# SwiGLU hidden dimension re-tiled into 126-row tiles, with new group sizes and zero-padded FFN weight layouts

A Trainium2 kernel in Tile, reviewed for correctness before it was run.

## The reference

~~~python
import jax, jax.numpy as jnp
from jax import lax
import numpy as np
D_MODEL = 2048
BATCH = 1
SEQ = 512
DEPTH = 1
CTX_LEN = 256
GRID_W = 64
D_MIX = D_MODEL
GLA_HEADS = 4
GLA_DK = 128
GLA_DV = 256
GLA_KW = GLA_HEADS * GLA_DK
GLA_VW = GLA_HEADS * GLA_DV
GATE_RANK = 16
GATE_NORM = 16.0
CHUNK = 64
CONV_W = D_MIX - GLA_VW
CONV_K = 3
FFN_HIDDEN = -(-8 * D_MODEL // (3 * 256)) * 256
IN_COLS = 2 * GLA_KW + 2 * GLA_VW + 2 * GATE_RANK + 3 * CONV_W
EPS = 1e-6
kernel_name = "hymba_style_gla_shortconv_flow_block"
def rmsnorm(x, g):
    x32 = x.astype(jnp.float32)
    y = x32 * lax.rsqrt(jnp.mean(x32 * x32, axis=-1, keepdims=True) + EPS)
    return y.astype(x.dtype) * g
def modulate(h, shift, scale):
    return h * (1.0 + scale) + shift
def split_proj(p):
    sizes = [GLA_KW, GLA_KW, GLA_VW, GLA_VW, GATE_RANK, GATE_RANK, CONV_W, CONV_W, CONV_W]
    idx = np.cumsum(sizes)[:-1].tolist()
    return jnp.split(p, idx, axis=-1)
def gla_chunked(q, k, v, log_a, s0):
    b_, n, h, _ = q.shape
    dv = v.shape[-1]
    nc = n // CHUNK
    def blk(t):
        return t.reshape(b_, nc, CHUNK, h, t.shape[-1]).transpose(0, 3, 1, 2, 4)
    q, k, v, log_a = blk(q), blk(k), blk(v), blk(log_a)
    cum = jnp.cumsum(log_a, axis=3)
    last = cum[:, :, :, -1:, :]
    q_e = q * jnp.exp(cum)
    k_e = k * jnp.exp(-cum)
    tri = jnp.tril(jnp.ones((CHUNK, CHUNK), dtype=bool))
    scores = jnp.where(tri, jnp.einsum('bhnid,bhnjd->bhnij', q_e, k_e), 0.0)
    o_intra = jnp.einsum('bhnij,bhnjv->bhniv', scores, v)
    ds = jnp.einsum('bhnjd,bhnjv->bhndv', k * jnp.exp(last - cum), v)
    decay = jnp.exp(last[:, :, :, 0, :])
    def step(s, inp):
        d, u = inp
        return d[..., None] * s + u, s
    s_final, s_prev = lax.scan(step, s0, (jnp.moveaxis(decay, 2, 0), jnp.moveaxis(ds, 2, 0)))
    s_prev = jnp.moveaxis(s_prev, 0, 2)
    o = o_intra + jnp.einsum('bhnid,bhndv->bhniv', q_e, s_prev)
    return o.transpose(0, 2, 3, 1, 4).reshape(b_, n, h, dv), s_final
def gla_bidir(q, k, v, la_f, la_b, s0_f, s0_b):
    o_f, s_f = gla_chunked(q, k, v, la_f, s0_f)
    flip = lambda t: jnp.flip(t, axis=1)
    o_b, s_b = gla_chunked(flip(q), flip(k), flip(v), flip(la_b), s0_b)
    return o_f + flip(o_b), s_f, s_b
def gla_inputs(q, k, v, lf, lb, w_gf, b_gf, w_gb, b_gb):
    b_, n = q.shape[:2]
    heads = lambda t, d: t.reshape(b_, n, GLA_HEADS, d).astype(jnp.float32)
    qh = heads(q, GLA_DK) * (GLA_DK ** -0.5)
    kh = heads(k, GLA_DK)
    vh = heads(v, GLA_DV)
    la_f = heads(jax.nn.log_sigmoid((lf @ w_gf + b_gf).astype(jnp.float32)) / GATE_NORM, GLA_DK)
    la_b = heads(jax.nn.log_sigmoid((lb @ w_gb + b_gb).astype(jnp.float32)) / GATE_NORM, GLA_DK)
    return qh, kh, vh, la_f, la_b
def conv_grid(u, w):
    b_, n, ch = u.shape
    rows = n // GRID_W
    gp = jnp.pad(u.reshape(b_, rows, GRID_W, ch), ((0, 0), (0, 0), (CONV_K // 2, CONV_K // 2), (0, 0)))
    y = sum(w[j] * gp[:, :, j:j + GRID_W] for j in range(CONV_K))
    return y.reshape(b_, n, ch)
def conv_seq(u, w):
    n = u.shape[1]
    up = jnp.pad(u, ((0, 0), (CONV_K // 2, CONV_K // 2), (0, 0)))
    return sum(w[j] * up[:, j:j + n] for j in range(CONV_K))
def mix_output(o_gla, g, cb, cc, cx, conv_fn, conv_w, gla_g, w_out):
    b_, n = g.shape[:2]
    o32 = o_gla * lax.rsqrt(jnp.mean(o_gla * o_gla, axis=-1, keepdims=True) + EPS)
    o = (o32.astype(g.dtype) * gla_g).reshape(b_, n, GLA_VW) * jax.nn.silu(g)
    y_conv = cb * conv_fn(cc * cx, conv_w)
    return jnp.concatenate([o, y_conv], axis=-1) @ w_out
def swiglu(h, wg, wu, wd):
    return (jax.nn.silu(h @ wg) * (h @ wu)) @ wd
def setup_inputs(seed: int = 0) -> dict:
    key = jax.random.key(seed)
    ks = jax.random.split(key, 24)
    nrm = lambda k, shape, s: jax.random.normal(k, shape, jnp.float32) * s
    D, L = D_MODEL, DEPTH
    return {
        "x": nrm(ks[0], (BATCH, SEQ, D), 1.0),
        "c": nrm(ks[1], (BATCH, D), 1.0),
        "ctx": nrm(ks[2], (BATCH, CTX_LEN, D), 1.0),
        "c_ctx": nrm(ks[3], (D,), 1.0),
        "w_mod": nrm(ks[4], (L, D, 6 * D), 0.5 * D ** -0.5),
        "b_mod": nrm(ks[5], (L, 6 * D), 0.01),
        "norm1_g": 1.0 + nrm(ks[6], (L, D), 0.05),
        "norm2_g": 1.0 + nrm(ks[7], (L, D), 0.05),
        "w_in": nrm(ks[8], (L, D, IN_COLS), D ** -0.5),
        "w_gate_f": nrm(ks[9], (L, GATE_RANK, GLA_KW), GATE_RANK ** -0.5),
        "b_gate_f": nrm(ks[10], (L, GLA_KW), 0.1),
        "w_gate_b": nrm(ks[11], (L, GATE_RANK, GLA_KW), GATE_RANK ** -0.5),
        "b_gate_b": nrm(ks[12], (L, GLA_KW), 0.1),
        "gla_norm_g": 1.0 + nrm(ks[13], (L, GLA_DV), 0.05),
        "conv_w": nrm(ks[14], (L, CONV_K, CONV_W), CONV_K ** -0.5),
        "w_out": nrm(ks[15], (L, D_MIX, D), D_MIX ** -0.5),
        "w_ffn_gate": nrm(ks[16], (L, D, FFN_HIDDEN), D ** -0.5),
        "w_ffn_up": nrm(ks[17], (L, D, FFN_HIDDEN), D ** -0.5),
        "w_ffn_down": nrm(ks[18], (L, FFN_HIDDEN, D), FFN_HIDDEN ** -0.5),
        "final_g": 1.0 + nrm(ks[19], (D,), 0.05),
    }
def reference(x, c, ctx, c_ctx, w_mod, b_mod, norm1_g, norm2_g, w_in, w_gate_f, b_gate_f,
              w_gate_b, b_gate_b, gla_norm_g, conv_w, w_out, w_ffn_gate, w_ffn_up, w_ffn_down,
              final_g):
    b_ = x.shape[0]
    for i in range(DEPTH):
        mx = jax.nn.silu(c) @ w_mod[i] + b_mod[i]
        mc = jax.nn.silu(c_ctx) @ w_mod[i] + b_mod[i]
        sh1, sc1, gt1, sh2, sc2, gt2 = [t[:, None, :] for t in jnp.split(mx, 6, axis=-1)]
        sh1c, sc1c, gt1c, sh2c, sc2c, gt2c = jnp.split(mc, 6, axis=-1)
        hc = modulate(rmsnorm(ctx, norm1_g[i]), sh1c, sc1c)
        qc, kc, vc, gc, lfc, lbc, cbc, ccc, cxc = split_proj(hc @ w_in[i])
        qh, kh, vh, la_f, la_b = gla_inputs(qc, kc, vc, lfc, lbc, w_gate_f[i], b_gate_f[i],
                                             w_gate_b[i], b_gate_b[i])
        s0 = jnp.zeros((b_, GLA_HEADS, GLA_DK, GLA_DV), jnp.float32)
        o_c, s_f, s_b = gla_bidir(qh, kh, vh, la_f, la_b, s0, s0)
        hx = modulate(rmsnorm(x, norm1_g[i]), sh1, sc1)
        q, k, v, g, lf, lb, cb, cc, cx = split_proj(hx @ w_in[i])
        qh, kh, vh, la_f, la_b = gla_inputs(q, k, v, lf, lb, w_gate_f[i], b_gate_f[i],
                                             w_gate_b[i], b_gate_b[i])
        o_x, _, _ = gla_bidir(qh, kh, vh, la_f, la_b, s_f, s_b)
        mix = mix_output(o_x, g, cb, cc, cx, conv_grid, conv_w[i], gla_norm_g[i], w_out[i])
        x_next = x + gt1 * mix
        h2 = modulate(rmsnorm(x_next, norm2_g[i]), sh2, sc2)
        x_next = x_next + gt2 * swiglu(h2, w_ffn_gate[i], w_ffn_up[i], w_ffn_down[i])
        if i < DEPTH - 1:
            mix_c = mix_output(o_c, gc, cbc, ccc, cxc, conv_seq, conv_w[i], gla_norm_g[i], w_out[i])
            ctx = ctx + gt1c * mix_c
            h2c = modulate(rmsnorm(ctx, norm2_g[i]), sh2c, sc2c)
            ctx = ctx + gt2c * swiglu(h2c, w_ffn_gate[i], w_ffn_up[i], w_ffn_down[i])
        x = x_next
    return rmsnorm(x, final_g)
_drawn_inputs = setup_inputs
def setup_inputs(seed=0):
    import zlib
    import numpy as np
    out = dict(_drawn_inputs(seed))
    spreads = {}
    factors = {'ctx': 3.25,
     'c_ctx': 4.959,
     'b_mod': 3.826,
     'norm2_g': 3.762,
     'w_gate_f': 3.641,
     'b_gate_f': 8.0,
     'w_gate_b': 3.18,
     'b_gate_b': 8.0,
     'gla_norm_g': 7.403}
    for name, (base, spread) in spreads.items():
        noise = np.random.default_rng([zlib.crc32(name.encode()), seed]).standard_normal(out[name].shape)
        drawn = base * np.exp(spread * noise) if base else spread * noise
        out[name] = __import__('jax').numpy.asarray(drawn.astype(out[name].dtype))
    for name, factor in factors.items():
        out[name] = (out[name] * factor).astype(out[name].dtype)
    return out
~~~

## The kernel before

This version passed the check below.

~~~python
from contextlib import ExitStack
import concourse.bass as bass
import concourse.tile as tile
from concourse import mybir
from concourse._compat import with_exitstack
F32 = mybir.dt.float32
F32R = mybir.dt.float32r
U8 = mybir.dt.uint8
AF = mybir.ActivationFunctionType
ALU = mybir.AluOpType
P = 128
D = 2048
KD = D // P
SEQ = 512
CTX = 256
NX = SEQ // P
NCT = CTX // P
HEADS = 4
DK = 128
DV = 256
CHUNK = 64
NCH = SEQ // CHUNK
GRID_W = 64
CONV_T = 8
FFN = 5632
HT = FFN // P
EPS = 1e-6
GATE_NORM = 16.0
QSCALE = DK ** -0.5
C_G1, C_G2, C_FG, C_BMOD, C_GLA, C_CONV = 0, 16, 32, 48, 144, 146
NCOLS = 170
B_ID, B_TRIF, B_TRIB, B_SUFF, B_SUFB, B_MF, B_MB, B_ONE, B_ONE16, B_SELX, B_SELC = range(11)
NBLK = 11
S_SEL, S_QUAD = 0, 2
NSM = 34
@with_exitstack
def tile_hybrid_block(
    ctx: ExitStack,
    tc: tile.TileContext,
    xT, cT, ccol, crow, cst, sm, cols, gates,
    wsc, wsh, wm2, wk, wv, wl, wq, wg, wc, wo, wfg, wfu, wfd,
    out,
):
    nc = tc.nc
    ALL = slice(None)
    cpool = ctx.enter_context(tc.tile_pool(name="cpool", bufs=1))
    wpool = ctx.enter_context(tc.tile_pool(name="wpool", bufs=1))
    xpool = ctx.enter_context(tc.tile_pool(name="xpool", bufs=24))
    pspool = ctx.enter_context(tc.tile_pool(name="pspool", bufs=1, space=bass.MemoryType.PSUM))
    def big(dtype=F32):
        return xpool.tile([P, SEQ], dtype, tag="t", name="big")
    def bank(name="bank"):
        return pspool.tile([P, 512], F32, tag="g", name=name, bufs=5)
    def abank(name="abank"):
        return pspool.tile([P, 512], F32, tag="a", name=name, bufs=3)
    def banks6():
        return [abank("acc6") for _ in range(3)] + [bank("acc6") for _ in range(3)]
    def mm(o, l, r, start, stop):
        nc.tensor.matmul(o, l, r, start=start, stop=stop, skip_group_check=True)
    def mm3(o, l, r, start, stop):
        mm(o, l[1], r[0], start, False)
        mm(o, l[0], r[1], False, False)
        mm(o, l[0], r[0], False, stop)
    def sl(pair, *idx):
        return pair[0][idx], pair[1][idx]
    def split(hi, lo, src, eng=None):
        nc.scalar.copy(hi, src)
        (eng or nc.vector).tensor_tensor(lo, src, hi, op=ALU.subtract)
    def split_scaled(hi, lo, src, scale):
        nc.scalar.activation(hi, src, AF.Copy, scale=scale)
        nc.vector.scalar_tensor_tensor(lo, src, scale, hi.bitcast(F32), op0=ALU.mult, op1=ALU.subtract)
    def split_shifted(hi, lo, src, shift):
        nc.scalar.activation(hi, src, AF.Identity, bias=shift)
        nc.vector.scalar_tensor_tensor(lo, src, shift, hi.bitcast(F32), op0=ALU.add, op1=ALU.subtract)
    def load_raw(src):
        n = src.shape[-1]
        r = wpool.tile([P, 1024], F32, tag="raw", name="raw", bufs=4)
        nc.sync.dma_start(r[:, :n], src)
        return r[:, :n]
    def load_w(src, k, eng=None):
        r = load_raw(src)
        n = r.shape[-1]
        hi = wpool.tile([P, 1024], F32R, tag="whi", name="whi", bufs=3)
        lo = wpool.tile([P, 1024], F32R, tag="wlo", name="wlo", bufs=3)
        split(hi[:, :n], lo[:, :n], r, eng)
        return (hi[:, :n].rearrange("p (k n) -> p k n", k=k),
                lo[:, :n].rearrange("p (k n) -> p k n", k=k))
    def tok(t, tt):
        return t[:, tt * P : tt * P + P]
    def col(i):
        return colt[:, i : i + 1]
    def rsqrt_of_sum(pool, s, scale, n):
        ms = pool.tile([P, n], F32, tag="rs_m", name="rs_m", bufs=2)
        t = pool.tile([P, n], F32, tag="rs_t", name="rs_t", bufs=2)
        r = pool.tile([P, n], F32, tag="rs_r", name="rs_r", bufs=2)
        nc.vector.tensor_scalar(ms, s, scale, EPS, op0=ALU.mult, op1=ALU.add)
        nc.scalar.activation(t, ms, AF.Sqrt)
        nc.vector.reciprocal(r, t)
        nc.vector.tensor_tensor(t, r, r, op=ALU.mult)
        nc.vector.tensor_tensor(t, t, ms, op=ALU.mult)
        nc.vector.tensor_scalar(t, t, -0.5, 1.5, op0=ALU.mult, op1=ALU.add)
        nc.vector.tensor_tensor(r, r, t, op=ALU.mult)
        return r
    def row_bcast(ps, pool, r):
        for tt in range(r.shape[-1]):
            dg = pool.tile([P, P], F32, tag="rb_d", name="rb_d", bufs=2)
            nc.vector.tensor_scalar(dg, ident, r[:, tt : tt + 1], None, op0=ALU.mult)
            mm(tok(ps, tt), ones, dg, tt == 0, True)
    cstt = cpool.tile([P, NBLK, P], F32, name="cstt")
    smt = cpool.tile([P, NSM], F32, name="smt")
    colt = cpool.tile([P, NCOLS], F32, name="colt")
    maskt = cpool.tile([P, 2, SEQ], U8, name="maskt")
    gatet = cpool.tile([33, 2, 512], F32, name="gatet")
    lfT = cpool.tile([33, SEQ + CTX], F32, name="lfT")
    modacc = cpool.tile([P, 64, 2], F32, name="modacc")
    modv = cpool.tile([P, 64], F32, name="modv")
    gsc2 = cpool.tile([P, KD], F32, name="gsc2")
    cbc = cpool.tile([P, D], F32, name="cbc")
    ident, ones, one16 = cstt[:, B_ID, :], cstt[:, B_ONE, :], cstt[:, B_ONE16, :]
    onecol = cstt[:, B_ONE, 0:1]
    selt = smt[:, S_SEL : S_SEL + 2]
    es_hx = ExitStack()
    hxpool = es_hx.enter_context(tc.tile_pool(name="hxpool", bufs=1))
    es_hc = ExitStack()
    hcpool = es_hc.enter_context(tc.tile_pool(name="hcpool", bufs=1, side="right"))
    ccolt = hcpool.tile([P, KD, 2], F32, name="ccolt")
    silsh = hcpool.tile([P, 2, KD, 32], F32, tag="lg", name="silsh")
    sil, shs = silsh[:, 0], silsh[:, 1]
    bsc1 = hcpool.tile([P, KD], F32, name="bsc1")
    nc.sync.dma_start(ccolt, ccol)
    nc.vector.memset(sil, 0.0)
    nc.gpsimd.memset(shs, 0.0)
    nc.scalar.activation(sil[:, 0, 2:4], sil[:, 0, 2:4], AF.Silu)
    nc.scalar.activation(sil[:, :, 0:2], ccolt, AF.Silu)
    def mod_cols(src, c0, n):
        pm = bank("pm")
        w = n * P
        nk = SEQ // w
        for k0 in range(0, KD, nk):
            r = big().rearrange("p (k n) -> p k n", n=w)
            nc.sync.dma_start(r, src[k0 : k0 + nk, :, c0 * P : c0 * P + w].rearrange("k p n -> p k n"))
            for kk in range(nk):
                k = k0 + kk
                j = 32 * (k % 4)
                mm(pm[j : j + 32, :w], sil[:, k, :], r[:, kk, :], k < 4, k >= 12)
        if src is wsc and c0 == 0:
            nc.sync.dma_start(smt, sm)
            nc.sync.dma_start(colt, cols)
            nc.vector.tensor_scalar(bsc1, colt[:, C_BMOD + KD : C_BMOD + 2 * KD], 1.0, None, op0=ALU.add)
            wk0.append(load_w(wk[0], 2))
        tm = hcpool.tile([P, 512], F32, tag="tm", name="tm", bufs=1)
        nc.scalar.copy(tm[:, :w], pm[:, :w])
        pc = bank("pc")
        for c in range(n):
            mm(pc[:, 2 * c : 2 * c + 2], tok(tm, c), selt, c == 0, True)
        return pc
    hx, hc, wk0 = [], [], []
    saccx, saccc = big(), big()[:, :CTX]
    sc_at, sc_n = {0: 1, 1: 1, 2: 2, 4: 2, 6: 2, 8: 2, 10: 2, 12: 2, 14: 2}, {}
    def scaled_chunk(i):
        if i in sc_at:
            pcs = mod_cols(wsc, i, sc_at[i])
            for c in range(sc_at[i]):
                gx = hcpool.tile([P, 2], F32, tag="gx", name="gx", bufs=4)
                nc.vector.tensor_scalar(gx, pcs[:, 2 * c : 2 * c + 2], bsc1[:, i + c : i + c + 1], col(C_G1 + i + c),
                                        op0=ALU.add, op1=ALU.mult)
                sc_n[i + c] = gx
        gx = sc_n[i]
        xt = big()
        nc.sync.dma_start(xt, xT[:, i, :])
        ct = big()[:, :CTX]
        nc.sync.dma_start(ct, cT[:, i, :])
        for n, src, acc, dst, pool, q in ((SEQ, xt, saccx, hx, hxpool, 0), (CTX, ct, saccc, hc, hcpool, 1)):
            hi = pool.tile([P, n], F32R, tag=f"hi{i}", name="hhi")
            lo = pool.tile([P, n], F32R, tag=f"lo{i}", name="hlo")
            split_scaled(hi, lo, src, gx[:, q : q + 1])
            dst.append((hi, lo))
            if i == 0:
                nc.scalar.activation(acc, src, AF.Square)
            else:
                sq = hcpool.tile([P, n], F32, tag=f"sq{q}", name="sq", bufs=2)
                nc.scalar.activation(sq, src, AF.Square)
                nc.gpsimd.tensor_tensor(acc, acc, sq, op=ALU.add)
    accs = banks6()
    acck, accc = accs[:HEADS], accs[HEADS:]
    scaled_chunk(0)
    for i in range(KD):
        if i % 2 == 0:
            wkp = load_w(wk[i // 2], 2) if i else wk0[0]
        if i + 1 < KD:
            scaled_chunk(i + 1)
        for h in range(HEADS):
            mm3(acck[h], sl(wkp, ALL, i % 2, slice(h * P, h * P + P)), hx[i], i == 0, i == KD - 1)
        for tt in range(NCT):
            mm3(accc[tt], sl(hc[i], ALL, slice(tt * P, tt * P + P)), sl(wkp, ALL, i % 2), i == 0, i == KD - 1)
    nc.sync.dma_start(cstt, cst)
    nc.sync.dma_start(gatet, gates)
    for d in range(2):
        for tt in range(NX):
            nc.gpsimd.tensor_copy(maskt[:, d, tt * P : tt * P + P], cstt[:, B_MF + d, :])
    kT, kc = [], []
    for h in range(HEADS):
        kT.append(big())
        (nc.scalar.copy if h % 2 else nc.vector.tensor_copy)(kT[h], acck[h])
    for tt in range(NCT):
        kc.append(big())
        (nc.scalar.copy if tt % 2 else nc.vector.tensor_copy)(kc[tt], accc[tt])
    pss = bank("pss")
    for tt in range(NX):
        mm(pss[:, tt : tt + 1], tok(saccx, tt), onecol, tt == 0, True)
    for tt in range(NCT):
        mm(pss[:, NX + tt : NX + tt + 1], tok(saccc, tt), onecol, False, True)
    r6 = rsqrt_of_sum(hcpool, pss[:, : NX + NCT], 1.0 / D, NX + NCT)
    rbx, rbc = big(), big()[:, :CTX]
    for dst, r in ((rbx, r6[:, :NX]), (rbc, r6[:, NX:])):
        pr = bank("pr")
        row_bcast(pr, hcpool, r)
        nc.scalar.copy(dst, pr[:, : dst.shape[-1]])
    wlt = big()
    wl3 = wlt.rearrange("p (k n) -> p k n", n=32)
    vx = [[None, None] for _ in range(HEADS)]
    vc = [[None, None] for _ in range(NCT)]
    hraw = {}
    def shift_chunk(i):
        for n, h, rb, q in ((SEQ, hx[i], rbx, 0), (CTX, hc[i], rbc, 1)):
            t = hcpool.tile([P, n], F32, tag=f"sq{q}", name="ht", bufs=2)
            nc.gpsimd.tensor_tensor(t, h[0].bitcast(F32), h[1].bitcast(F32), op=ALU.add)
            nc.vector.tensor_tensor(t, t, rb, op=ALU.mult)
            sh = shs[:, i, q : q + 1]
            if q == 0:
                nc.vector.tensor_scalar(t, t, sh, None, op0=ALU.add)
                split(h[0], h[1], t)
                hraw[i] = t
            else:
                split_shifted(h[0], h[1], t, sh)
    def stat(i, tt):
        if tt < NX:
            return sl(hx[i], ALL, slice(tt * P, tt * P + P))
        return sl(hc[i], ALL, slice((tt - NX) * P, (tt - NX) * P + P))
    def lf_part(pl, i):
        j = 32 * (i % 4)
        mm(pl[j : j + 32, :], wl3[:, i, :], hraw[i], i < 4, i >= 12)
    def lf_finish(pl, a, n):
        t = hcpool.tile([P, SEQ], F32, tag="lfs", name="lfs", bufs=1)
        nc.scalar.copy(t[:, :n], pl[:, :n])
        ps = bank("ps")
        mm(ps[:32, :n], smt[:, S_QUAD : S_QUAD + 32], t[:, :n], True, True)
        nc.scalar.copy(lfT[:32, a : a + n], ps[:32, :n])
    nc.sync.dma_start(wlt, wl.rearrange("p k n -> p (k n)"))
    nc.vector.memset(lfT[32:33, :], 1.0)
    accv = banks6()
    pl = bank("pl")
    for i in range(KD):
        if i % 2 == 0:
            wvp = load_w(wv[0, i // 2], 2)
        for tt in range(NX + NCT):
            mm3(accv[tt], stat(i, tt), sl(wvp, ALL, i % 2), i == 0, i == KD - 1)
        if i % 4 == 3:
            pcs = mod_cols(wsh, i - 3, 4)
            for c in range(4):
                nc.vector.tensor_scalar(shs[:, i - 3 + c, 0:2], pcs[:, 2 * c : 2 * c + 2], col(C_BMOD + i - 3 + c),
                                        None, op0=ALU.add)
        if i >= 4:
            shift_chunk(i - 4)
        if i >= 5:
            lf_part(pl, i - 5)
    for tt in range(NX):
        for hh in range(2):
            if tt % 2 == 0:
                vx[hh][tt // 2] = xpool.tile([P, 2, DV], F32, tag="t", name="vx")
            nc.scalar.activation(vx[hh][tt // 2][:, tt % 2, :], accv[tt][:, hh * DV : hh * DV + DV], AF.Copy,
                                 scale=r6[:, tt : tt + 1])
    for tt in range(NCT):
        vc[tt][0] = big()
        nc.vector.tensor_scalar(vc[tt][0], accv[NX + tt], r6[:, NX + tt : NX + tt + 1], None, op0=ALU.mult)
    for h in range(HEADS):
        nc.vector.tensor_tensor(kT[h], kT[h], rbx, op=ALU.mult)
    nc.sync.dma_start(cbc, crow.partition_broadcast(P))
    nc.scalar.activation(cbc, cbc, AF.Silu)
    nmod, owed = [0], [0.0]
    def mod_some(n, last):
        owed[0] += n
        while owed[0] >= 1 and nmod[0] < last:
            j = nmod[0]
            for hf in range(2):
                w = load_raw(wm2[j][:, hf * 1024 : hf * 1024 + 1024])
                nc.vector.tensor_tensor_reduce(
                    out=w, in0=w, in1=cbc[:, hf * 1024 : hf * 1024 + 1024], scale=1.0, scalar=0.0,
                    op0=ALU.mult, op1=ALU.add, accum_out=modacc[:, j, hf : hf + 1])
            nmod[0] += 1
            owed[0] -= 1
    def mod_finish(a, b):
        nc.vector.tensor_tensor(modv[:, a:b], modacc[:, a:b, 0], modacc[:, a:b, 1], op=ALU.add)
        nc.vector.tensor_tensor(modv[:, a:b], modv[:, a:b], colt[:, C_BMOD + 32 + a : C_BMOD + 32 + b], op=ALU.add)
    def shares(i):
        if i == 0:
            sh_t["pl"] = bank("pl")
        pl, j = sh_t["pl"], 32 * (i % 4)
        for part in range(2):
            mm(pl[j : j + 32, :CTX], wl3[:, i, :], hc[i][part].bitcast(F32), i < 4 and part == 0, i >= 12 and part == 1)
        if i % 8 == 0:
            sh_t["pb"] = bank("pb")
        pb = sh_t["pb"]
        w = load_raw((wk if i < 8 else wv[0])[i % 8]).rearrange("p (k n) -> p k n", k=2)
        for kk in range(2):
            k = 2 * (i % 8) + kk
            jj = 32 * (k % 4)
            mm(pb[jj : jj + 32, :], shs[:, k, :], w[:, kk, :], k < 4, k >= 12)
        if i % 8 == 7:
            t = hcpool.tile([P, SEQ], F32, tag="lfs", name="bs", bufs=1)
            nc.scalar.copy(t, pb)
            pbc = bank("pbc")
            mm(pbc, cstt[:, B_SELC, :], t, True, True)
            if i < 8:
                for tt in range(NCT):
                    nc.vector.scalar_tensor_tensor(kc[tt], kc[tt], r6[:, NX + tt : NX + tt + 1], pbc,
                                                   op0=ALU.mult, op1=ALU.add)
                pbk = bank("pbk")
                for h in range(HEADS):
                    mm(pbk[:, 2 * h : 2 * h + 2], tok(t, h), selt, h == 0, True)
                bk = hcpool.tile([P, 8], F32, name="bk")
                nc.vector.tensor_copy(bk, pbk[:, :8])
                for h in range(HEADS):
                    nc.vector.tensor_scalar(kT[h], kT[h], bk[:, 2 * h : 2 * h + 1], None, op0=ALU.add)
            else:
                for tt in range(NCT):
                    nc.vector.tensor_tensor(vc[tt][0], vc[tt][0], pbc, op=ALU.add)
                pbx = bank("pbx")
                mm(pbx, cstt[:, B_SELX, :], t, True, True)
                for hh in range(2):
                    for t2 in range(2):
                        for u in range(2):
                            v = vx[hh][t2][:, u, :]
                            nc.vector.tensor_tensor(v, v, pbx[:, hh * DV : hh * DV + DV], op=ALU.add)
    sh_t = {}
    accv = banks6()
    for i in range(KD):
        if i % 2 == 0:
            wvp = load_w(wv[1, i // 2], 2)
        for tt in range(NX + NCT):
            mm3(accv[tt], stat(i, tt), sl(wvp, ALL, i % 2), i == 0, i == KD - 1)
        if i < 4:
            shift_chunk(KD - 4 + i)
        if i < 5:
            lf_part(pl, KD - 5 + i)
        elif i == 5:
            lf_finish(pl, 0, SEQ)
        else:
            for k in ((2 * i - 12, 2 * i - 11) if i < 12 else (i,)):
                shares(k)
    for tt in range(NX):
        for hh in range(2):
            if tt % 2 == 0:
                vx[2 + hh][tt // 2] = xpool.tile([P, 2, DV], F32, tag="t", name="vx")
            nc.scalar.copy(vx[2 + hh][tt // 2][:, tt % 2, :], accv[tt][:, hh * DV : hh * DV + DV])
    for tt in range(NCT):
        vc[tt][1] = big()
        nc.vector.tensor_copy(vc[tt][1], accv[NX + tt])
    lf_finish(sh_t["pl"], SEQ, CTX)
    def log_gates(pool, tag, pzs, las):
        t = pool.tile([P, 2, 512], F32, tag=tag, name="lg")
        for i in range(2):
            nc.scalar.activation(t[:, i, :], pzs[i], AF.Abs)
        nc.scalar.activation(t, t, AF.Exp, scale=-1.0)
        nc.scalar.activation(t, t, AF.Ln, bias=onecol)
        for i in range(2):
            nc.vector.scalar_tensor_tensor(las[i], pzs[i], 0.0, t[:, i, :], op0=ALU.min, op1=ALU.subtract)
    def proj_units(acc, wsrc, x, units=(0, 1), part=ALL):
        for n, u in enumerate(units):
            w = load_w(wsrc[u], 8)
            for k in range(8):
                mm3(acc[:, part], sl(w, ALL, k), sl(x[8 * u + k], ALL, part), n == 0 and k == 0, n == 1 and k == 7)
            yield
    def proj_pair(accs, wsrcs, x, units, part, ws=None, eng=None):
        for n, u in enumerate(units):
            kept = ws is not None and n == 0
            if not kept:
                ws = [load_w(src[u], 8, None if n else eng) for src in wsrcs]
            aw = list(zip(accs, ws))
            for k, (acc, w) in ([(k, a) for a in aw for k in range(8)] if kept else
                                [(k, a) for k in range(8) for a in aw]):
                mm3(acc[:, part], sl(w, ALL, k), sl(x[8 * u + k], ALL, part), n == 0 and k == 0, n == 1 and k == 7)
        return ws
    def run(*gens):
        for g in gens:
            for _ in g:
                pass
    S0 = []
    q_t = {}
    def do_q(h):
        acc = abank("acc")
        yield from proj_units(acc, wq[h], hx)
        q_t[h] = big()
        nc.scalar.activation(q_t[h], acc, AF.Copy, scale=QSCALE)
    def do_ctx():
        las, kds = [], [[], []]
        for d in range(2):
            pzs = [bank("pzs") for _ in range(NCT)]
            for tt in range(NCT):
                mm(pzs[tt], lfT[:, SEQ + tt * P : SEQ + tt * P + P], gatet[:, d, :], True, True)
            las.append([big() for _ in range(NCT)])
            log_gates(hcpool, "lg", pzs, las[d])
            yield
        for d in range(2):
            for tt in range(NCT):
                pz = bank("pz")
                whole = tt == d
                mm(pz, cstt[:, B_SUFF + d, :], las[d][tt], True, not whole)
                if whole:
                    mm(pz, one16, las[d][1 - tt], False, True)
                tag, bufs = (("sq0", 2), (("lfs", "tm")[tt], 1))[d]
                e = hcpool.tile([P, 512], F32, tag=tag, name="kdc", bufs=bufs)
                nc.scalar.activation(e, pz, AF.Exp)
                nc.vector.tensor_tensor(e, e, kc[tt], op=ALU.mult)
                kds[d].append(e)
            yield
        S0[:] = [xpool.tile([P, 2, DV], F32, tag="t", name="s0") for h in range(HEADS)]
        for d in range(2):
            for hp in range(2):
                pz = bank("pz")
                for hh in range(2):
                    h = 2 * hp + hh
                    for tt in range(NCT):
                        mm(pz[:, hh * DV : hh * DV + DV], tok(kds[d][tt], h), vc[tt][hp][:, hh * DV : hh * DV + DV],
                           hh == 0 and tt == 0, tt == 1)
                for hh in range(2):
                    nc.any.tensor_copy(S0[2 * hp + hh][:, d, :], pz[:, hh * DV : hh * DV + DV])
            yield
    mix = [None] * 16
    def do_g(h):
        for vh in range(2):
            acc = abank("acc")
            yield from proj_units(acc, wg[2 * h + vh], hx)
            t = big()
            nc.scalar.activation(t, acc, AF.Silu)
            mix[2 * h + vh] = t
    def weave(stages, fill):
        for _ in stages:
            next(fill, None)
            mod_some(0.7, 48)
        for _ in fill:
            mod_some(0.7, 48)
    weave(do_ctx(), (None for g in (do_q(0), do_q(1)) for _ in g))
    es_hc.close()
    es_g = ExitStack()
    gp = es_g.enter_context(tc.tile_pool(name="gp", bufs=1, side="right"))
    msk = []
    for d in range(2):
        t = gp.tile([P, SEQ], F32, name=f"msk{d}")
        nc.gpsimd.memset(t, 0.0)
        msk.append(t)
    las = [[gp.tile([P, 512], F32, name=f"la{d}_{tt}") for tt in range(NX)] for d in range(2)]
    def do_gates():
        for tt in range(NX):
            pzs = [bank("pzs") for _ in range(2)]
            for d in range(2):
                mm(pzs[d], tok(lfT, tt), gatet[:, d, :], True, True)
            log_gates(gp, "on", pzs, [las[0][tt], las[1][tt]])
            yield
    def do_gla(h):
        pk = bank("pk")
        for tt in range(NX):
            nc.tensor.transpose(tok(pk, tt), tok(kT[h], tt), ident)
        kn = gp.tile([P, 512], F32, tag="kn", name="kn")
        nc.scalar.copy(kn, pk)
        qe, kd, dec, kes = [], [], [], []
        blocks = lambda t, i: t.rearrange("p (b t) -> p b t", t=P)[:, :, i]
        for d in range(2):
            mid, far = ((P // 2 - 1, P - 1), (P // 2, 0))[d]
            pcm = bank("pcm")
            for tt in range(NX):
                mm(tok(pcm, tt), tok(las[d][tt], h), cstt[:, B_TRIF + d, :], tt == 0, True)
            e = gp.tile([P, 512], F32, tag=f"qe{d}", name="qe")
            nc.scalar.activation(e, pcm, AF.Exp)
            ke = gp.tile([P, 512], F32, tag="ke", name="ke", bufs=2)
            nc.scalar.activation(ke, pcm, AF.Exp, scale=-1.0)
            dc = gp.tile([P, 2, NX], F32, tag=f"dec{d}", name="dc")
            nc.vector.tensor_copy(dc[:, 0, :], blocks(e, mid))
            nc.vector.tensor_tensor(dc[:, 1, :], blocks(e, mid), blocks(e, far), op=ALU.mult)
            nc.vector.tensor_tensor(e, e, q_t[h], op=ALU.mult)
            nc.vector.tensor_copy(blocks(e, mid), blocks(q_t[h], mid))
            nc.vector.tensor_tensor(ke, ke, kT[h], op=ALU.mult)
            nc.vector.tensor_copy(blocks(ke, mid), blocks(kT[h], mid))
            psf = bank("psf")
            for tt in range(NX):
                mm(tok(psf, tt), cstt[:, B_SUFF + d, :], tok(las[d][tt], h), tt == 0, True)
            kk = gp.tile([P, 512], F32, tag=f"kd{d}", name="kk")
            nc.scalar.activation(kk, psf, AF.Exp)
            nc.vector.tensor_tensor(kk, kk, kn, op=ALU.mult)
            qe.append(e)
            kd.append(kk)
            dec.append(dc)
            kes.append(ke)
            yield
        for d in range(2):
            psc = bank("psc")
            for tt in range(NX):
                mm(tok(psc, tt), tok(kes[d], tt), tok(qe[d], tt), tt == 0, True)
            nc.vector.copy_predicated(msk[d], maskt[:, d, :], psc)
        sc = big()
        nc.vector.tensor_tensor(sc, msk[0], msk[1], op=ALU.add)
        po = [bank("po") for _ in range(2)]
        vpart = lambda tt: vx[h][tt // 2][:, tt % 2, :]
        opart = lambda tt: po[tt // 2][:, (tt % 2) * DV : (tt % 2) * DV + DV]
        S = [S0[h][:, 0, :], S0[h][:, 1, :]]
        for step in range(NX):
            tts = (step, NX - 1 - step)
            smid = []
            for d in range(2):
                t = gp.tile([P, DV], F32, tag=f"sm{d}", name="sm", bufs=2)
                nc.scalar.activation(t, S[d], AF.Copy, scale=dec[d][:, 0, tts[d] : tts[d] + 1])
                smid.append(t)
            if step < NX - 1:
                pd = bank("pd")
                for d in range(2):
                    mm(pd[:, d * DV : d * DV + DV], tok(kd[d], tts[d]), vpart(tts[d]), d == 0, True)
                for d in range(2):
                    sn = gp.tile([P, DV], F32, tag=f"s{d}", name="sn", bufs=2)
                    nc.vector.scalar_tensor_tensor(sn, S[d], dec[d][:, 1, tts[d] : tts[d] + 1],
                                                   pd[:, d * DV : d * DV + DV], op0=ALU.mult, op1=ALU.add)
                    S[d] = sn
            for d in range(2):
                mm(opart(tts[d]), tok(qe[d], tts[d]), smid[d], step == 0, False)
            yield
        for tt in range(NX):
            mm(opart(tt), tok(sc, tt), vpart(tt), False, tt % 2 == 1)
        on = gp.tile([P, NX, DV], F32, tag="on", name="on")
        ss = gp.tile([P, NX], F32, tag="ss", name="ss")
        for tt in range(NX):
            nc.scalar.activation(on[:, tt, :], opart(tt), AF.Square, accum_out=ss[:, tt : tt + 1])
        r = rsqrt_of_sum(gp, ss, 1.0 / DV, NX)
        for tt in range(NX):
            nc.scalar.activation(on[:, tt, :], opart(tt), AF.Copy, scale=r[:, tt : tt + 1])
        yield
        for vh in range(2):
            pt = bank("pt")
            for tt in range(NX):
                nc.tensor.transpose(tok(pt, tt), on[:, tt, vh * P : vh * P + P], ident)
            m = mix[2 * h + vh]
            nc.vector.scalar_tensor_tensor(m, pt, col(C_GLA + vh), m, op0=ALU.mult, op1=ALU.mult)
    def do_conv(c):
        acc = abank("acc")
        yield from proj_units(acc, wc[2, c], hx)
        xs = big()
        nc.scalar.copy(xs, acc)
        acc = abank("acc")
        yield from proj_units(acc, wc[1, c], hx)
        nc.vector.tensor_tensor(xs, xs, acc, op=ALU.mult)
        y = big()
        w = [col(C_CONV + j * CONV_T + c) for j in range(3)]
        nc.vector.tensor_scalar(y, xs, w[1], None, op0=ALU.mult)
        y3 = y.rearrange("p (r t) -> p r t", t=GRID_W)
        u3 = xs.rearrange("p (r t) -> p r t", t=GRID_W)
        nc.vector.scalar_tensor_tensor(y3[:, :, 1:], u3[:, :, :-1], w[0], y3[:, :, 1:], op0=ALU.mult, op1=ALU.add)
        nc.vector.scalar_tensor_tensor(y3[:, :, :-1], u3[:, :, 1:], w[2], y3[:, :, :-1], op0=ALU.mult, op1=ALU.add)
        acc = abank("acc")
        yield from proj_units(acc, wc[0, c], hx)
        nc.vector.tensor_tensor(y, y, acc, op=ALU.mult)
        mix[8 + c] = y
    weave(do_gates(), (None for g in (do_g(0), do_conv(0)) for _ in g))
    for h in range(HEADS):
        fill = [do_conv(c) for c in (2 * h, 2 * h + 1) if c]
        if h + 1 < HEADS:
            fill.insert(0, do_g(h + 1))
        if h + 2 < HEADS:
            fill.insert(0, do_q(h + 2))
        weave(do_gla(h), (None for g in fill for _ in g))
    mod_some(48, 48)
    owed[0] = 0.0
    mod_finish(0, 48)
    nc.vector.tensor_scalar(gsc2, modv[:, 32:48], 1.0, None, op0=ALU.add)
    nc.vector.tensor_tensor(gsc2, gsc2, colt[:, C_G2 : C_G2 + KD], op=ALU.mult)
    es_g.close()
    es_hx.close()
    xnpool = ctx.enter_context(tc.tile_pool(name="xnpool", bufs=1, side="right"))
    mpool = ctx.enter_context(tc.tile_pool(name="mpool", bufs=1))
    def pair(i):
        return (mpool.tile([P, SEQ], F32R, tag=f"hi{i}", name="mhi"),
                mpool.tile([P, SEQ], F32R, tag=f"lo{i}", name="mlo"))
    order = list(range(8, 16)) + list(range(8))
    mh = [None] * 16
    for i in order:
        mh[i] = pair(i)
        split(*mh[i], mix[i])
    HALF = SEQ // 2
    parts = (slice(0, HALF), slice(HALF, SEQ))
    xn = []
    sacc = xnpool.tile([P, SEQ], F32, name="sacc")
    def square(m, t, acc):
        s = acc if m == 0 else xnpool.tile([P, SEQ], F32, tag="sqn", name="sqn", bufs=2)[:, : t.shape[-1]]
        nc.scalar.activation(s, t, AF.Square)
        if m:
            nc.gpsimd.tensor_tensor(acc, acc, s, op=ALU.add)
    def row_scale(sums):
        pms = bank("pms")
        for n, t in enumerate(sums):
            for t2 in range(2):
                mm(pms[:, t2 : t2 + 1], tok(t, t2), onecol, n == 0 and t2 == 0, n == len(sums) - 1)
        r = rsqrt_of_sum(xnpool, pms[:, :2], 1.0 / D, 2)
        pr = bank("pr")
        row_bcast(pr, xnpool, r)
        t = xnpool.tile([P, HALF], F32, tag="rbc", name="rbc", bufs=2)
        nc.scalar.copy(t, pr[:, :HALF])
        return t
    NSPLIT = 2
    pre = []
    for m in range(KD):
        pre.append(big())
        nc.sync.dma_start(pre[m], xT[:, m, :])
        xn.append(xnpool.tile([P, SEQ], F32, tag=f"xn{m}", name="xn"))
    def residual(m, acc, part):
        t = xn[m][:, part]
        nc.vector.scalar_tensor_tensor(t, acc[:, part], modv[:, m : m + 1], pre[m][:, part], op0=ALU.mult, op1=ALU.add)
        nc.vector.tensor_scalar(pre[m][:, part], t, gsc2[:, m : m + 1], None, op0=ALU.mult)
    for m in range(KD - NSPLIT):
        acc = abank("acc")
        run(proj_units(acc, wo[m], mh, (1, 0)))
        residual(m, acc, ALL)
        square(m, xn[m], sacc)
    h2 = [None] * KD
    orders = (range(KD), order)
    def wout_last(hf, ws=None):
        part = parts[hf]
        ms = range(KD - NSPLIT, KD)
        accs = [abank("acc") for _ in ms]
        ws = proj_pair(accs, [wo[m] for m in ms], mh, ((1, 0), (0, 1))[hf], part, ws)
        sums = [sacc[:, part]]
        for m, acc in zip(ms, accs):
            residual(m, acc, part)
            sums.append(xnpool.tile([P, HALF], F32, tag="sqh", name="sqh", bufs=2))
            nc.scalar.activation(sums[-1], xn[m][:, part], AF.Square)
        return sums, ws
    def norm2(hf, rb):
        part = parts[hf]
        for i in orders[hf]:
            if h2[i] is None:
                h2[i] = pair(i)
            t = pre[i][:, part]
            (nc.vector if i % 2 == 0 else nc.gpsimd).tensor_tensor(t, t, rb, op=ALU.mult)
            split_shifted(h2[i][0][:, part], h2[i][1][:, part], t, modv[:, 16 + i : 17 + i])
    sums, ws = wout_last(0)
    rb = row_scale(sums)
    sums, _ = wout_last(1, ws)
    norm2(0, rb)
    rb = row_scale(sums)
    def swiglu(ag, au, dst, part):
        t = big()[:, part]
        nc.scalar.activation(t, ag[:, part], AF.Silu)
        nc.vector.tensor_tensor(t, t, au[:, part], op=ALU.mult)
        split(dst[0][:, part], dst[1][:, part], t)
    groups = [(8 * g, min(8, HT - 8 * g)) for g in range((HT + 7) // 8)]
    for gi, (h0, nh) in enumerate(groups):
        act = []
        for ht in range(h0, h0 + nh):
            ag, au = abank("ag"), abank("au")
            act.append((big(F32R), big(F32R)))
            if ht == 0:
                ws = proj_pair((ag, au), (wfg[0], wfu[0]), h2, (0, 1), parts[0], eng=nc.gpsimd)
                norm2(1, rb)
                swiglu(ag, au, act[0], parts[0])
                proj_pair((ag, au), (wfg[0], wfu[0]), h2, (1, 0), parts[1], ws)
                swiglu(ag, au, act[0], parts[1])
                continue
            run(proj_units(ag, wfg[ht], h2), proj_units(au, wfu[ht], h2))
            swiglu(ag, au, act[-1], ALL)
            mod_some(2.5, 64)
        if gi == 0:
            mod_finish(48, 64)
        if gi == len(groups) - 1:
            break
        for m in range(KD):
            acc = abank("acc")
            w = load_w(wfd[m][:, h0 * P : (h0 + nh) * P], nh)
            for k in range(nh):
                mm3(acc, sl(w, ALL, k), act[k], k == 0, k == nh - 1)
            nc.vector.scalar_tensor_tensor(xn[m], acc, modv[:, 48 + m : 49 + m], xn[m], op0=ALU.mult, op1=ALU.add)
    put_t = {}
    def put(i, hf, rb):
        if i % 2 == 0:
            put_t[hf] = big()
        t, x = put_t[hf][:, parts[i % 2]], xn[i][:, parts[hf]]
        if scaled(i, hf):
            nc.gpsimd.tensor_tensor(t, x, rb, op=ALU.mult)
        else:
            nc.vector.scalar_tensor_tensor(t, x, col(C_FG + i), rb, op0=ALU.mult, op1=ALU.mult)
        if i % 2 == 1:
            nc.sync.dma_start(out[hf, i // 2], put_t[hf])
    scaled = lambda i, hf: hf == 1 and i in (3, 6, 9, 12)
    wl_ = []
    for hf, part in enumerate(parts):
        for m in range(KD):
            if hf == 0:
                wl_.append(pair(m))
                split(*wl_[m], load_raw(wfd[m][:, h0 * P : (h0 + nh) * P]))
            acc = abank("acc")
            for k in range(nh):
                mm3(acc[:, part], [tok(t, k) for t in wl_[m]], sl(act[k], ALL, part), k == 0, k == nh - 1)
            t = xn[m][:, part]
            nc.vector.scalar_tensor_tensor(t, acc[:, part], modv[:, 48 + m : 49 + m], t, op0=ALU.mult, op1=ALU.add)
            if m < KD - 1:
                square(m, t, sacc[:, part])
                if scaled(m, hf):
                    nc.scalar.activation(t, t, AF.Copy, scale=col(C_FG + m))
            else:
                last = xnpool.tile([P, HALF], F32, tag="sqh", name="sqh", bufs=2)
                nc.scalar.activation(last, t, AF.Square)
            if hf == 1:
                put(m, 0, rb)
        rb = row_scale([sacc[:, part], last])
    for i in range(KD):
        put(i, 1, rb)
def _constants(np):
    i = np.arange(P)
    a, b = i[:, None], i[None, :]
    w = np.float32(1.0 / GATE_NORM)
    h = P // 2
    blk = np.zeros((P, NBLK, P), np.float32)
    blk[:, B_ID] = a == b
    blk[:, B_TRIF] = ((b >= h) & (a >= h) & (a <= b)) * w - ((b < h) & (a > b) & (a < h)) * w
    blk[:, B_TRIF, h - 1] = (i < h) * w
    blk[:, B_TRIB] = ((b < h) & (a < h) & (a >= b)) * w - ((b >= h) & (a < b) & (a >= h)) * w
    blk[:, B_TRIB, h] = (i >= h) * w
    blk[:, B_SUFF] = (a > b) * w
    blk[:, B_SUFB] = (a < b) * w
    blk[:, B_MF] = a <= b
    blk[:, B_MB] = a >= b
    blk[:, B_ONE] = 1.0
    blk[:, B_ONE16] = w
    blk[:, B_SELX] = (a % 32 == 0) & (b >= 0)
    blk[:, B_SELC] = (a % 32 == 1) & (b >= 0)
    sm = np.zeros((P, NSM), np.float32)
    for q in range(2):
        sm[:, S_SEL + q] = i % 32 == q
    sm[:, S_QUAD : S_QUAD + 32] = (a % 32) == np.arange(32)[None, :]
    return blk, sm
def _layout(np, inputs):
    f = lambda n: np.asarray(inputs[n], dtype=np.float32)
    def ktiles(w):
        n = w.shape[1] // P
        return w.reshape(2, 8, P, n, P).transpose(3, 0, 2, 1, 4).reshape(n, 2, P, 1024)
    def kpairs(w):
        return w.reshape(8, 2, P, 512).transpose(0, 2, 1, 3).reshape(8, P, 1024)
    def colmaj(v):
        return v.reshape(-1, P).T
    x, cx, c, cc = f("x")[0], f("ctx")[0], f("c")[0], f("c_ctx")
    w_in, w_mod = f("w_in")[0], f("w_mod")[0]
    blk, sm = _constants(np)
    cols = np.concatenate(
        [colmaj(f("norm1_g")[0]), colmaj(f("norm2_g")[0]), colmaj(f("final_g")), colmaj(f("b_mod")[0]),
         colmaj(f("gla_norm_g")[0])] + [colmaj(f("conv_w")[0][j]) for j in range(3)], axis=1)
    gates = np.zeros((33, 2, 512), np.float32)
    gates[0:16, 0] = f("w_gate_f")[0]
    gates[16:32, 1] = f("w_gate_b")[0]
    gates[32, 0] = f("b_gate_f")[0]
    gates[32, 1] = f("b_gate_b")[0]
    conv = w_in[:, 3104:]
    return {
        "xT": x.T.reshape(KD, P, SEQ).transpose(1, 0, 2),
        "cT": cx.T.reshape(KD, P, CTX).transpose(1, 0, 2),
        "ccol": np.stack([colmaj(c), colmaj(cc)], axis=2),
        "crow": c,
        "cst": blk, "sm": sm, "cols": cols, "gates": gates,
        "wsc": w_mod[:, 2048:4096].reshape(KD, P, D),
        "wsh": w_mod[:, 0:2048].reshape(KD, P, D),
        "wm2": w_mod[:, 4096:].T.reshape(64, P, D),
        "wk": kpairs(w_in[:, 512:1024]),
        "wv": np.stack([kpairs(w_in[:, 1024:1536]), kpairs(w_in[:, 1536:2048])]),
        "wl": w_in[:, 3072:3104].reshape(KD, P, 32).transpose(1, 0, 2),
        "wq": ktiles(w_in[:, 0:512]),
        "wg": ktiles(w_in[:, 2048:3072]),
        "wc": np.stack([ktiles(conv[:, j * 1024 : j * 1024 + 1024]) for j in range(3)]),
        "wo": ktiles(f("w_out")[0]),
        "wfg": ktiles(f("w_ffn_gate")[0]),
        "wfu": ktiles(f("w_ffn_up")[0]),
        "wfd": f("w_ffn_down")[0].reshape(HT, P, KD, P).transpose(2, 1, 0, 3).reshape(KD, P, FFN),
    }
def kernel(**inputs):
    import numpy as np
    import concourse.bacc as bacc
    from concourse.bass_utils import run_bass_kernel_spmd
    nc = bacc.Bacc("TRN2", target_bir_lowering=False, num_devices=1, dynamic_dma_scratch_size=1024)
    arrays, args = {}, []
    for name, a in _layout(np, inputs).items():
        arrays[name] = np.ascontiguousarray(a)
        args.append(nc.dram_tensor(name, a.shape, mybir.dt.from_np(a.dtype), kind="ExternalInput").ap())
    args.append(nc.dram_tensor("outT", (2, KD // 2, P, SEQ), F32, kind="ExternalOutput").ap())
    with tile.TileContext(nc) as tc:
        tile_hybrid_block(tc, *args)
    r = run_bass_kernel_spmd(nc, [arrays], core_ids=[0])
    o = r.results[0]["outT"]
    o = o.reshape(2, KD // 2, P, 2, SEQ // 2).transpose(0, 4, 1, 3, 2)
    return np.ascontiguousarray(o).reshape(1, SEQ, D)
~~~

## The change

The FFN hidden dimension of 5632 is cut into 45 tiles of 126 units instead of 44 tiles of 128, with the last tile padded by zero columns and rows on the host. The gate and up projections write 126 PSUM partitions, and the activation and down projection work on the same 126 partitions. Hidden tiles are grouped as five groups of seven, one of six and one of four, so the final group keeps the four-tile shape that the resident last-group weights need. The shared projection helpers take the output height from the weight tile, so the other projections stay at 128.

~~~diff
--- before.py
+++ after.py
@@ -22,9 +22,10 @@
 NCH = SEQ // CHUNK
 GRID_W = 64
 CONV_T = 8
 FFN = 5632
-HT = FFN // P
+TH = 126
+HT = -(-FFN // TH)
 EPS = 1e-6
 GATE_NORM = 16.0
 QSCALE = DK ** -0.5
 C_G1, C_G2, C_FG, C_BMOD, C_GLA, C_CONV = 0, 16, 32, 48, 144, 146
@@ -368,9 +369,10 @@
     def proj_units(acc, wsrc, x, units=(0, 1), part=ALL):
         for n, u in enumerate(units):
             w = load_w(wsrc[u], 8)
             for k in range(8):
-                mm3(acc[:, part], sl(w, ALL, k), sl(x[8 * u + k], ALL, part), n == 0 and k == 0, n == 1 and k == 7)
+                mm3(acc[: w[0].shape[-1], part], sl(w, ALL, k), sl(x[8 * u + k], ALL, part),
+                    n == 0 and k == 0, n == 1 and k == 7)
             yield
     def proj_pair(accs, wsrcs, x, units, part, ws=None, eng=None):
         for n, u in enumerate(units):
             kept = ws is not None and n == 0
@@ -378,9 +380,10 @@
                 ws = [load_w(src[u], 8, None if n else eng) for src in wsrcs]
             aw = list(zip(accs, ws))
             for k, (acc, w) in ([(k, a) for a in aw for k in range(8)] if kept else
                                 [(k, a) for k in range(8) for a in aw]):
-                mm3(acc[:, part], sl(w, ALL, k), sl(x[8 * u + k], ALL, part), n == 0 and k == 0, n == 1 and k == 7)
+                mm3(acc[: w[0].shape[-1], part], sl(w, ALL, k), sl(x[8 * u + k], ALL, part),
+                    n == 0 and k == 0, n == 1 and k == 7)
         return ws
     def run(*gens):
         for g in gens:
             for _ in g:
@@ -643,13 +646,14 @@
     sums, _ = wout_last(1, ws)
     norm2(0, rb)
     rb = row_scale(sums)
     def swiglu(ag, au, dst, part):
-        t = big()[:, part]
-        nc.scalar.activation(t, ag[:, part], AF.Silu)
-        nc.vector.tensor_tensor(t, t, au[:, part], op=ALU.mult)
-        split(dst[0][:, part], dst[1][:, part], t)
-    groups = [(8 * g, min(8, HT - 8 * g)) for g in range((HT + 7) // 8)]
+        t = big()[:TH, part]
+        nc.scalar.activation(t, ag[:TH, part], AF.Silu)
+        nc.vector.tensor_tensor(t, t, au[:TH, part], op=ALU.mult)
+        split(dst[0][:TH, part], dst[1][:TH, part], t)
+    sizes = [7] * 5 + [6, 4]
+    groups = [(sum(sizes[:g]), n) for g, n in enumerate(sizes)]
     for gi, (h0, nh) in enumerate(groups):
         act = []
         for ht in range(h0, h0 + nh):
             ag, au = abank("ag"), abank("au")
@@ -671,9 +675,9 @@
         for m in range(KD):
             acc = abank("acc")
             w = load_w(wfd[m][:, h0 * P : (h0 + nh) * P], nh)
             for k in range(nh):
-                mm3(acc, sl(w, ALL, k), act[k], k == 0, k == nh - 1)
+                mm3(acc, sl(w, slice(0, TH), k), sl(act[k], slice(0, TH)), k == 0, k == nh - 1)
             nc.vector.scalar_tensor_tensor(xn[m], acc, modv[:, 48 + m : 49 + m], xn[m], op0=ALU.mult, op1=ALU.add)
     put_t = {}
     def put(i, hf, rb):
         if i % 2 == 0:
@@ -693,9 +697,9 @@
                 wl_.append(pair(m))
                 split(*wl_[m], load_raw(wfd[m][:, h0 * P : (h0 + nh) * P]))
             acc = abank("acc")
             for k in range(nh):
-                mm3(acc[:, part], [tok(t, k) for t in wl_[m]], sl(act[k], ALL, part), k == 0, k == nh - 1)
+                mm3(acc[:, part], [tok(t, k)[:TH] for t in wl_[m]], sl(act[k], slice(0, TH), part), k == 0, k == nh - 1)
             t = xn[m][:, part]
             nc.vector.scalar_tensor_tensor(t, acc[:, part], modv[:, 48 + m : 49 + m], t, op0=ALU.mult, op1=ALU.add)
             if m < KD - 1:
                 square(m, t, sacc[:, part])
@@ -737,8 +741,15 @@
     f = lambda n: np.asarray(inputs[n], dtype=np.float32)
     def ktiles(w):
         n = w.shape[1] // P
         return w.reshape(2, 8, P, n, P).transpose(3, 0, 2, 1, 4).reshape(n, 2, P, 1024)
+    def htiles(w):
+        w = np.concatenate([w, np.zeros((D, HT * TH - FFN), np.float32)], axis=1)
+        return w.reshape(2, 8, P, HT, TH).transpose(3, 0, 2, 1, 4).reshape(HT, 2, P, 8 * TH)
+    def hrows(w):
+        t = np.zeros((HT, P, D), np.float32)
+        t[:, :TH] = np.concatenate([w, np.zeros((HT * TH - FFN, D), np.float32)]).reshape(HT, TH, D)
+        return t.reshape(HT, P, KD, P).transpose(2, 1, 0, 3).reshape(KD, P, HT * P)
     def kpairs(w):
         return w.reshape(8, 2, P, 512).transpose(0, 2, 1, 3).reshape(8, P, 1024)
     def colmaj(v):
         return v.reshape(-1, P).T
@@ -769,11 +780,11 @@
         "wq": ktiles(w_in[:, 0:512]),
         "wg": ktiles(w_in[:, 2048:3072]),
         "wc": np.stack([ktiles(conv[:, j * 1024 : j * 1024 + 1024]) for j in range(3)]),
         "wo": ktiles(f("w_out")[0]),
-        "wfg": ktiles(f("w_ffn_gate")[0]),
-        "wfu": ktiles(f("w_ffn_up")[0]),
-        "wfd": f("w_ffn_down")[0].reshape(HT, P, KD, P).transpose(2, 1, 0, 3).reshape(KD, P, FFN),
+        "wfg": htiles(f("w_ffn_gate")[0]),
+        "wfu": htiles(f("w_ffn_up")[0]),
+        "wfd": hrows(f("w_ffn_down")[0]),
     }
 def kernel(**inputs):
     import numpy as np
     import concourse.bacc as bacc
~~~

## The check

The check is the build for the chip, then a run in the instruction-level simulator with its race detector on. The run must end, and the outputs must be finite and agree with the reference within bounds. The ways it can end:

A. it passes
B. a data race: two accesses to the same memory (SBUF, PSUM or DRAM) that nothing orders, a PSUM bank conflict among them
C. a semaphore race: a wait that different increments can meet, or an increment or clear that is not ordered with a wait and can change what the wait sees
D. deadlock or hang: instructions wait on each other for ever, whether the build finds the cycle, the simulator stops, or the run times out
E. NaN or inf turns up in an output or on the way
F. wrong values: finite, but they differ from the reference by more than the check allows
G. a read of memory that was never written or still holds another tile's data, or an access out of bounds
H. the build refuses the kernel: no space, an operand or instruction that the hardware rules do not allow, or a check of the builder such as low-precision accumulation
I. the chip stops the program with an error

## The review, before the run

**Layouts.** `HT = -(-FFN // TH)` is 45, and 45·126 = 5670, so the padding is 38. `htiles` yields rows of 8·126 = 1008 floats, which fit the 1024-wide `raw`, `whi` and `wlo` tiles. `load_w(..., 8)` then gives `[128, 8, 126]`. `hrows` keeps a 128-column pitch per hidden tile and zero-fills rows 126 and 127, so `h0 * P` still indexes correctly and the last slice ends at 45·128 = 5760. Padded hidden units give silu(0)·0 = 0. Safe.

**Uninitialised rows.** Rows 126 and 127 of `ag`, `au`, `t` and `act` are never written. `swiglu` reads `[:TH]`, and both down projections slice operands with `slice(0, TH)` or `[:TH]`. Safe.

**PSUM.** Each 126-row group opens with `start` on its own bank. By the Trainium skill's page "PSUM — Partial Sum Buffer", clearing covers whole 32-partition quadrants, so a later 128-row group in that slot starts clean. Two half-width parts share a bank sequentially, as before. Safe.

**Shared helpers.** `acc[: w[0].shape[-1], part]` is 128 for `wq`, `wg`, `wc` and `wo`, so those are unchanged.

**Slots.** A group now holds at most 14 `act` slots instead of 16 in the 24-slot tag. The final group is still 4 tiles, so `wl_` pairs are 512 wide. Deadlock is less likely than before.

**Builder rules.** F32R matmuls with 126 stationary columns or K = 126 start at partition 0 and have even widths. No rule shown forbids them.

**Work metered by the hidden-tile loop.** This place deserves the least trust. The gate vector for the FFN residual, `modv[:, 48:64]`, comes from `modacc[:, 48:64, :]`. Those columns are filled only by `mod_some(2.5, 64)` inside `for ht in range(h0, h0 + nh)`. The `ht == 0` trip leaves through `continue` and never calls it. `owed[0] = 0.0` was set after `mod_some(48, 48)`, so there is no credit and `nmod[0]` is 48.

- Before: group 0 had 8 tiles, so 7 calls, 17.5 units owed, and all 16 columns done.
- After: group 0 has 7 tiles, so 6 calls. They process 2, 3, 2, 3, 2, 3 columns, which is 15, and `nmod[0]` ends at 63.

Then `if gi == 0: mod_finish(48, 64)` adds `modacc[:, 48:64, 0]` and `modacc[:, 48:64, 1]`. Column 63 has not been written. `modacc` is a `cpool` tile with no memset, and that pool lives for the whole kernel, so no earlier tile occupied the bytes. `j = 63` is computed by the first `mod_some` of group 1, after the read, and `mod_finish` is never repeated.

Tile cannot repair this. It orders accesses by the order traced, so the late write merely waits for the early read. That gives no race and no deadlock.

The simulator fills never-written memory with NaN, so `modv[:, 63]` becomes NaN. In group 0's down loop at `m = 15`, `modv[:, 48 + m : 49 + m]` multiplies `acc` into `xn[15]`. That row block turns NaN, and `square` or `last` carries it into the final norm's sums, so every output would become NaN.

The root cause is a read of unwritten bytes, but the bytes hold NaN rather than another tile's data. The symptom should therefore be a non-finite value at or after the `mod_finish` add. The remaining doubt is whether the tool names it as an uninitialised read.

A repair is `mod_some(16, 64)` before `mod_finish(48, 64)`, or a rate of at least 16/6 per tile.

Chances: A 3%, B 1%, C 0%, D 1%, E 59%, F 2%, G 30%, H 4%, I 0%.

Forecast: E

## The result

The version read memory that it had not written, or went out of bounds.

~~~text
RuntimeError: Attempt to read data for sbuf tensor modacc_73 (id: 12) accessed memory that's partially uninitialized
~~~

## The repair

A later version passed the same check. Against the failing version:

~~~diff
--- before.py
+++ after.py
@@ -667,7 +667,7 @@
                 continue
             run(proj_units(ag, wfg[ht], h2), proj_units(au, wfu[ht], h2))
             swiglu(ag, au, act[-1], ALL)
-            mod_some(2.5, 64)
+            mod_some(3, 64)
         if gi == 0:
             mod_finish(48, 64)
         if gi == len(groups) - 1:
~~~

## Why

**The fault.** The change shortens the first hidden group from eight tiles to seven, but a different computation was paced by that group's loop.

The last 16 modulation columns, `modacc[:, 48:64, :]`, feed the gate of the FFN residual, `modv[:, 48 + m : 49 + m]`. They are filled only through `mod_some(2.5, 64)`, called once per hidden tile except the first. They are read by `if gi == 0: mod_finish(48, 64)` at the end of the first group.

**The starting state.** `mod_some(48, 48)` before the FFN brings `nmod[0]` to 48, and `owed[0] = 0.0` clears the credit. The trip with `ht == 0` leaves through `continue`, so it makes no call.

**The counts.**
- Before, the first group had 8 tiles and made 7 calls. They owe 7 × 2.5 = 17.5 columns, and the cap `nmod[0] < last` stops at 64. All 16 columns were written, with 1.5 to spare.
- After, `sizes = [7] * 5 + [6, 4]` gives 7 tiles and 6 calls, which owe 15 columns. The calls handle 2, 3, 2, 3, 2 and 3 columns, and `nmod[0]` stops at 63.

`mod_finish(48, 64)` then reads 16 columns of `modacc`, of which 15 are written. `modacc` has no memset. Its only writes are the `accum_out=modacc[:, j, hf : hf + 1]` outputs. Column 63 would be written by the first `mod_some` of the second group, which comes after the read in code order. Tile preserves that order, so it makes the late write wait for the read and cannot move it ahead.

This fits the message: `modacc` is named, and the access is "partially uninitialized". The other reader of the tile, `mod_finish(0, 48)`, has all of its 48 columns written, because `mod_some(48, 48)` just before it completes whatever the `mod_some(0.7, 48)` calls left. Only the second call remains.

**The repair.** The single changed line, `mod_some(3, 64)`, makes six calls owe 18 columns. They handle 3, 3, 3, 3, 3 and 1, so `nmod[0]` is 64 before `mod_finish(48, 64)` runs. The cap discards the excess. This cures the fault, because the missing column is now computed from its own weights before it is read. Clearing `modacc` would only have silenced the check and left that column's gate at its bias.

The repair leaves everything else alone: the 126-row tiles, `htiles`, `hrows`, the `[:TH]` slices and the sliced accumulators. The repaired version passed with all of them, so they have no part in the fault. The rest of `sizes` has no part either; only the first entry sets the number of calls before the read.

**What is not settled.** The message gives no line or column, so column 63 follows from the count. The run stopped at the read, so no output of the failing version was seen. The repair still depends on the group size: 3 per call needs at least 6 calls, and six tiles in the first group would make 5 calls and 15 columns again (not run).

## On a chip

The code says it would do harm: `modv[:, 63]` would be formed from whatever bytes SBUF held and is never recomputed, so the gate of the last feature block would be wrong in every group, and through the final norm's sum of squares every output could shift. No chip run is shown, and the size of the error would depend on the leftover bytes.

## The review in hindsight

The review found the cause exactly: six calls instead of seven, 15 columns, `nmod[0]` at 63, and a read of column 63 in `mod_finish(48, 64)`. The deciding step was to treat the hidden-tile loop as the meter for `mod_some` and count its calls, including the `ht == 0` trip that makes none.

It chose E where the result was G. The step that went wrong is "The symptom should therefore be a non-finite value at or after the `mod_finish` add." That assumed the simulator would let the NaN flow until a value check caught it, and it weighed the bytes against only the second half of G, another tile's data, though it left 30% on G for the doubt it named. G's wording includes memory that was never written, and the tool refused the read itself, before any NaN could be reported.

One proposed repair is also too tight. "a rate of at least 16/6 per tile" holds in exact arithmetic, but 16/6 rounds down in Python floats. Six such additions leave the sum just below 16, so the loop would handle 2, 3, 2, 3, 3 and 2 columns, 15 in all (not run). The other proposal, `mod_some(16, 64)` before the finish, does not have this problem.

## What to carry to other kernels

When a change alters a loop's trip count or grouping, look for unrelated work that is metered by the same loop, and count its calls up to the first reader, leaving out trips that exit through `continue` before they reach the call. Here a rate that had 1.5 columns to spare over seven calls fell one short over six. A scheduler that orders accesses by code order cannot rescue a producer written after its consumer. Better to finish the remaining work explicitly just before the read, as `mod_some(48, 48)` does for the first 48 columns.
